# A change to a kernel

A Trainium2 kernel in raw Bass. Each change is traced through the code before it is run; then its result is given, and at the end why.

## The inputs

From the reference program:

~~~python
D_MODEL = 1024
BATCH = 1
SEQ = 256
DEPTH = 1
HEAD_DIM = 64
RWKV_HEADS = D_MODEL // HEAD_DIM
RWKV_WIDTH = RWKV_HEADS * HEAD_DIM
DECAY_LORA = 64
AAA_LORA = 64
GATE_LORA = 160
RWKV_COLS = 3 * RWKV_WIDTH + DECAY_LORA + AAA_LORA + GATE_LORA
GN_EPS = 64e-5
ATTN_PAIRS = ((128, 1), (512, 4), (2048, 16))
ATTN_GROUPS = 3
ATTN_HEADS_PER_GROUP = 4
ATTN_HEADS = ATTN_GROUPS * ATTN_HEADS_PER_GROUP
ATTN_WIDTH = ATTN_HEADS * HEAD_DIM
N_BRANCHES = 2
IN_COLS = RWKV_COLS + 3 * ATTN_WIDTH + N_BRANCHES * D_MODEL
D_FF = 2816
RMS_EPS = 1e-6
NEG_INF = -1e30
DEPTH_2 = 2
CTX_LEN = 256
GRID_W = 64
NORM_EPS = 1e-6
ML_HEADS = 4
ML_DK = 256
ML_DV = 256
ML_W = ML_HEADS * ML_DV
ML_CHUNK = 128
DA_HEADS = 8
DA_DH = 64
DA_DV = 2 * DA_DH
DA_QK_W = DA_HEADS * 2 * DA_DH
DA_V_W = DA_HEADS * DA_DV
Q_BLOCK = 128
ROPE_BASE = 10000.0
FN_GROUPS = 4
FN_GC = 256
FN_W = FN_GROUPS * FN_GC
N_BRANCH = 3
D_FF_2 = -(-8 * D_MODEL // (3 * 256)) * 256
D_IN = sum(IN_SPLITS)
def setup_inputs(seed=0):
    out = dict(first_inputs(seed))
    for name, value in second_inputs(seed + 1).items():
        if name != "x":
            out[name + "_2"] = value
    return out
def setup_inputs(seed=0):
    import zlib
    import numpy as np
    out = dict(_drawn_inputs(seed))
    spreads = {}
    factors = {'b_gate': 4.469,
     'rwkv_w2': 8.0,
     'rwkv_a0': 5.036,
     'rwkv_k_k': 2.939,
     'rwkv_ln_b': 8.0,
     'attn_q_norm': 8.0,
     'attn_k_norm': 8.0,
     'norm_g_2': 5.396,
     'ml_head_g_2': 8.0,
     'da_lam_2': 3.852,
     'da_head_g_2': 8.0,
     'final_g_2': 2.789}
    for name, (base, spread) in spreads.items():
        noise = np.random.default_rng([zlib.crc32(name.encode()), seed]).standard_normal(out[name].shape)
        drawn = base * np.exp(spread * noise) if base else spread * noise
        out[name] = __import__('jax').numpy.asarray(drawn.astype(out[name].dtype))
    for name, factor in factors.items():
        out[name] = (out[name] * factor).astype(out[name].dtype)
    return out
~~~

## The kernel

This version passes the check below. Parts that the changes do not touch are left out, as marked.

~~~python
import math
from contextlib import ExitStack
import concourse.bass as bass
from concourse import mybir
F32 = mybir.dt.float32
ALU = mybir.AluOpType
ACT = mybir.ActivationFunctionType
AX = mybir.AxisListType
P = 128
D = 1024
KT = D // P
T = 256
FF = 2816
FT = FF // P
SLOTS = 3
SLAB = 32 * P
# ... lines 17 to 24 left out
    def add(name, slabs, done, act, dve, down=False):
# ... lines 26 to 45 left out
    for la in range(2):
# ... lines 47 to 65 left out
        self.act_end = act0 + slabs * act
# ... lines 67 to 83 left out
ST, ORDER = make_stages()
# ... lines 85 to 99 left out
class Tally:
# ... lines 101 to 103 left out
    def at(self, name):
# ... lines 105 to 109 left out
    def wait(self, name, k=1):
        self.n[name] = self.n.get(name, 0) + k
        self.eng.wait_ge(self.sems[name], self.at(name))
    def step(self, ins):
        ins.then_inc(self.sems[self.own], 1)
        self.wait(self.own)
    def out(self, ins, name):
        ins.then_inc(self.sems[name], 1)
        self.wait(name)
# ... lines 119 to 129 left out
PCOL = {}
# ... lines 131 to 135 left out
    for la in range(2):
# ... lines 137 to 147 left out
C2 = {"ml": 0, "dft_t": 1792, "dft_c": 2816, "cos": 3840, "sin": 4096, "perm": 4352}
C2_N = 4480
CHUNK_WORDS = 2560
def program(nc, x_in, ctx_in, wide_in, down_in, par_in, const_in, const1_in, const2_in, out, dbg=None):
    with ExitStack() as ctx:
        sem_names = [
            "landed0", "landed1", "landed2", "loads", "block2_free", "consts2", "out_done",
            "tile_done", "act_out", "dve_out", "silu_ready",
            "act_steps", "dve_steps",
            "squares_ready", "sums_ready", "means_ready", "roots_ready", "h_ready", "x_ready",
            "shift_staged", "shift_done", "lora_ready", "rwkv_in_ready", "rwkv_mid",
# ... lines 159 to 165 stand in the diff
        def sb(name, n):
            return ctx.enter_context(nc.sbuf_tensor(name, [P, n], F32))
        ring = sb("weights", SLOTS * SLAB)
        par = sb("params", NPAR)
        com = sb("common", C_COMMON)
        C = sb("masks", max(C2_N, C1_N + CHUNK_WORDS))
        X = sb("x_T", KT * 2 * T)
        H = sb("h_T", KT * 2 * T)
        G = sb("merged_T", KT * 2 * T)
        A = sb("arena", 20480)
# ... lines 176 to 179 left out
        bank = [ctx.enter_context(nc.psum_tensor(f"bank{b}", [P, 512], F32)) for b in range(8)]
        ident, ones, pair = com[:, 0:128], com[:, 128:256], com[:, 256:384]
        def pc(name, k=0, n=1):
            base = PCOL[name][0]
# ... lines 184 to 191 left out
        X2, H2, G2 = tiles(X, 0, KT, 2 * T), tiles(H, 0, KT, 2 * T), tiles(G, 0, KT, 2 * T)
        HALF = KT * T
        def wtile(st, j, q, n=P):
            base = st.slot(j) * SLAB + q * P
# ... lines 196 to 203 left out
        lam = small[:, 256:260]
        stat = small[:, 260:400]
# ... lines 206 to 210 left out
        def ml_keys(d, q):
            if q < 2:
                own = list(range(0, q + 1)) if d == 0 else list(range(q, 2))
                return own + [2, 3]
            return list(range(2, q + 1)) if d == 0 else list(range(q, 4))
        def token_outputs_back(t, transpose, base, qtiles, nf):
            y = tiles(A, base, 4, D)
            t.wait("dve_for_pe")
            for k in range(nf):
                if k >= 4:
                    t.wait("dve_for_pe")
                for q in range(qtiles):
                    last = transpose(bank[4 + k % 4][:, q * P:(q + 1) * P], y[:, q, k * P:(k + 1) * P])
                last.then_inc(S["pe_for_dve"], 1)
            t.wait("dve_for_pe", 4)
# ... lines 226 to 229 left out
        ROWS_NCM = A[:, 18448:18960]
        ROWS_EM = A[:, 18960:19472]
        ROWS_1 = A[:, 19472:19984]
        ML_COLS = A[:, 19984:20048].rearrange("p (n c d h) -> p n c d h", n=2, c=4, d=2)
        small_c = cond[:, :].rearrange("p (k s) -> p k s", k=KT)
        lam_in = small[:, 16:18]
        Y_ML = 12304
# ... lines 237 to 242 stand in the diff
        @block.sync
        def _(sp):
# ... lines 245 to 247 left out
            sp.dma_start(C[:, 0:C1_N], const1_in).then_inc(S["loads"], 16)
            for n, st in enumerate(ORDER):
                if st.name == "l0_ml_q":
                    sp.wait_ge(S["block2_free"], 1)
                    sp.dma_start(C[:, 0:C2_N], const2_in).then_inc(S["consts2"], 16)
                    sp.dma_start(H2[:, :, T:], ctx_in).then_inc(S["consts2"], 16)
                def load(j, i, st=st):
                    if st.slab0 + j >= SLOTS:
                        sp.wait_ge(S["tile_done"], used_by(st.slab0 + j - SLOTS) + i * SLOTS * st.done)
                    src = (wide_in, st.wide0) if st.words == SLAB else (down_in, st.down0)
                    base = st.slot(j) * SLAB
                    k = src[1] + j + i * SLOTS
                    view = src[0][bass.ds(k, 1)].rearrange("a p n -> (a p) n")
                    sp.dma_start(ring[:, base:base + st.words], view).then_inc(S[f"landed{st.slot(j)}"], 16)
                over_slabs(sp, st.slabs, load, SLOTS)
        @block.tensor
        def _(pe):
            t = Tally(pe, S, None)
            mm = nc.tensor.matmul
            def matmul(out, lhsT, rhs, start=True, stop=True):
                return mm(out, lhsT, rhs, start=start, stop=stop, skip_group_check=True)
            def transpose(out, in_):
                return nc.tensor.transpose(out, in_, ident[0:in_.shape[0], 0:in_.shape[0]])
            def enter(st):
                if st.act0:
                    pe.wait_ge(S["act_out"], st.act0)
# ... lines 274 to 277 left out
            def project(st, rhs, n, kt=KT, drains=None):
                enter(st)
                def body(j, i):
                    arrived(st, j, i)
                    for c in range(4):
                        if j >= 1:
                            name, pos = drains[c]
                            per = st.act if name == "act_out" else st.dve
                            base = st.act0 if name == "act_out" else st.dve0
                            pe.wait_ge(S[name], base + per * (j - 1) + pos + 1 + i * (SLOTS * per))
                        for k in range(kt):
                            last = matmul(bank[c][:, 0:n], wtile(st, j, c * kt + k), rhs(k), start=k == 0, stop=k == kt - 1)
                        last.then_inc(S["tile_done"], 1)
                over_slabs(pe, st.slabs, body, 1)
            by_act = [("act_out", c) for c in range(4)]
            by_dve = [("dve_out", c) for c in range(4)]
            by_pairs = [("dve_out", c % 2) for c in range(4)]
            def project_tokens(st, lhs, n_tok, width, groups=4):
                enter(st)
                for j in range(st.slabs):
                    arrived(st, j)
                    for q in range(n_tok):
                        if j >= 1:
                            name = "act_out" if st.act else "dve_out"
                            base, per = (st.act0, st.act) if st.act else (st.dve0, st.dve)
                            pe.wait_ge(S[name], base + per * (j - 1) + q + 1)
                        for k in range(KT):
                            last = matmul(bank[q][:, 0:width], lhs(k, q), wtile(st, j, 0, KT * width)[:, k * width:(k + 1) * width],
                                          start=k == 0, stop=k == KT - 1)
                        last.then_inc(S["tile_done"], 1)
# ... lines 308 to 326 left out
                    last.then_inc(S["tile_done"], 1)
# ... lines 328 to 346 left out
                last.then_inc(S["tile_done"], 1)
# ... lines 348 to 366 left out
                    last.then_inc(S["tile_done"], 1)
# ... lines 368 to 395 left out
                    last.then_inc(S["tile_done"], 1)
# ... lines 397 to 482 left out
            t.wait("dve_for_pe")
# ... lines 484 to 487 left out
            last.then_inc(S["pe_for_dve"], 1)
# ... lines 489 to 491 left out
            project(ST["dil_qk"], lambda k: H1[:, k], T, drains=by_act)
            project_tokens(ST["dil_v"], lambda k, q: H1[:, k, q * P:(q + 1) * P], 2, 384)
            for half in range(2):
                if half == 0:
                    t.wait("act_for_pe")
                else:
                    t.wait("dve_for_pe")
                for b in range(3):
                    src = A[:, 7680 + (3 * half + b) * 512:7680 + (3 * half + b + 1) * 512]
                    last = matmul(bank[4 + b][:, :], pair, src)
                last.then_inc(S["pe_for_dve"], 1)
            t.wait("dve_for_pe")
            y1 = tiles(A, 13824, 2, 768)
            def dil_scores(h):
                if h >= 2:
                    t.wait("probs_in")
                rows = slice(64 * (h % 2), 64 * (h % 2) + 64)
# ... lines 509 to 522 stand in the diff
                for q in range(2):
                    for k in range(2):
# ... lines 525 to 535 stand in the diff
            for q in range(2):
                for b in range(2):
                    for c in range(3):
                        last = transpose(bank[4 + 2 * q + b][:, c * P:(c + 1) * P], y1[:, q, (3 * b + c) * P:(3 * b + c + 1) * P])
            last.then_inc(S["pe_for_dve"], 1)
            merge("dil", H1, tiles(A, 0, 6, T), T, kt=6)
            pe.wait_ge(S["dve_out"], ST["mix_out"].dve0)
            t.wait("dve_for_pe")
            project(ST["mix_out"], lambda k: G1[:, k], T, drains=by_dve)
# ... lines 545 to 547 left out
            for la in range(2):
                nq = 2 * T if la == 0 else T
                p = f"l{la}_"
                qtiles = nq // P
# ... lines 552 to 565 stand in the diff
                        last = transpose(bank[5 + n][:, c * P:(c + 1) * P], rows_gi_em(n)[:, c * P:(c + 1) * P])
                last.then_inc(S["pe_for_dve"], 1)
# ... lines 568 to 613 stand in the diff
                    return (0, 4) if q < 2 else (2, 4)
                def da_scores(n):
                    h, q = units[n]
                    k0, k1 = keys_of(q)
                    if n >= 2:
                        t.wait("probs_in")
                    for m in range(2):
# ... lines 621 to 647 stand in the diff
                merge(p + "da", H2, tiles(A, 0, KT, 2 * T), nq)
                project_tokens(ST[p + "fn"], lambda k, q: H2[:, k, q * P:(q + 1) * P], qtiles, 512)
                pe.wait_ge(S["act_out"], ST[p + "fn"].act_end)
# ... lines 651 to 676 left out
                t.wait("dve_for_pe")
                project(ST[p + "out"], lambda k: G2[:, k, 0:nq], nq, drains=by_dve)
# ... lines 679 to 682 left out
        def _(act):
            t = Tally(act, S, "act_steps")
            af = nc.scalar.activation
            def tiles_of(st, body):
                def one(j, i):
                    for c in range(st.act):
                        act.wait_ge(S["tile_done"], st.done0 + st.done * j + c + 1 + i * (SLOTS * st.done))
                        ins = body(c, j, i)
                        ins.then_inc(S["act_out"], 1)
                        act.wait_ge(S["act_out"], st.act0 + st.act * j + c + 1 + i * (SLOTS * st.act))
                over_slabs(act, st.slabs, one, 0)
# ... lines 694 to 700 left out
            def ffn(name, width):
                st = ST[name + "_up"]
                base = silu_count[0]
# ... lines 704 to 706 left out
                        act.wait_ge(S["tile_done"], st.done0 + 4 * j + c + 1 + i * (4 * SLOTS))
# ... lines 708 to 712 left out
            def merge(name, width, bias=None, gates_at=16384):
                gt = tiles(A, gates_at, 4, 2 * T)
                for half in range(2):
                    st = ST[f"{name}_gate{half}"]
                    act.wait_ge(S["dve_out"], st.dve0)
                    tiles_of(st, lambda c, j, i: af(gt[:, c, 0:width], bank[c][:, 0:width], ACT.Sigmoid,
                                                    bias=pc(bias[0], bias[1] + 4 * half + c) if bias else 0.0))
# ... lines 720 to 730 left out
                        act.wait_ge(S["tile_done"], st.done0 + st.done * j + c + 1)
# ... lines 732 to 741 left out
            for q in range(24):
                j, c = q // 3, q % 3
                act.wait_ge(S["tile_done"], st.done0 + q + 1)
                src = bank[q % 4][:, 0:T]
# ... lines 746 to 752 left out
            act.wait_ge(S["act_out"], st.act_end)
            t.wait("dve_for_act")
# ... lines 755 to 761 left out
            t.wait("dve_for_act")
            t.out(af(slot(sBH), slot(sL), ACT.Exp), "act_for_dve")
            t.wait("dve_for_act")
            t.out(af(slot(sKH), slot(sL), ACT.Exp, scale=-1.0), "act_for_dve")
            t.wait("dve_for_act")
# ... lines 767 to 774 left out
                act.wait_ge(S["tile_done"], ada_st.done0 + j + 1 + i * SLOTS)
# ... lines 776 to 786 left out
            t.wait("dve_for_act")
# ... lines 788 to 792 left out
            for j in range(3):
                for c in range(4):
                    act.wait_ge(S["tile_done"], st.done0 + 4 * j + c + 1)
                    af(qk[:, 4 * j + c], bank[c][:, 0:T], ACT.Copy).then_inc(S["act_out"], 1)
            act.wait_ge(S["act_out"], st.act_end)
            t.out(af(A[:, 7680:10752], A[:, 3072:6144], ACT.Square), "act_for_pe")
# ... lines 799 to 813 stand in the diff
            merge("dil", T, bias=("b_gate", 8))
            norm(X1, T)
            ffn("ffn2", T)
            for la in range(2):
                nq = 2 * T if la == 0 else T
                qtiles = nq // P
                p = f"l{la}_"
                t.wait("pe_for_act")
                t.out(af(lam[:, 0:2], bank[5][:, 0:2], ACT.Exp), "act_for_dve")
# ... lines 823 to 833 stand in the diff
                t.step(af(ROWS_L, ROWS_L, ACT.Exp, scale=-1.0))
# ... lines 835 to 846 stand in the diff
                t.out(af(stat[:, 16:32], stat[:, 0:16], ACT.Sqrt), "act_for_dve")
                o_gate = tiles(A, 4096, KT, 2 * T)
                tiles_of(ST[p + "ml_o"], lambda c, j, i: af(o_gate[:, 4 * j + c, 0:nq], bank[c][:, 0:nq], ACT.Sigmoid))
                merge(p + "ml", nq)
                act.wait_ge(S["dve_out"], ST[p + "da_q"].dve0)
                tiles_of(ST[p + "da_q"], lambda c, j, i: af(qT[:, 4 * j + c, 0:nq], bank[c][:, 0:nq], ACT.Copy))
# ... lines 853 to 869 stand in the diff
                t.out(af(stat[:, 64:96], stat[:, 32:64], ACT.Sqrt), "act_for_dve")
                merge(p + "da", nq)
# ... lines 872 to 889 left out
            t.wait("dve_for_act")
# ... lines 891 to 893 left out
        def _(dve):
            t = Tally(dve, S, "dve_steps")
            tt, ts, stt = nc.vector.tensor_tensor, nc.vector.tensor_scalar, nc.vector.scalar_tensor_tensor
            mul, add, sub = ALU.mult, ALU.add, ALU.subtract
            def tiles_of(st, body, cs=(0, 1, 2, 3)):
                def one(j, i):
                    for n, c in enumerate(cs):
                        dve.wait_ge(S["tile_done"], st.done0 + st.done * j + c + 1 + i * (SLOTS * st.done))
                        ins = body(n, j, i)
                        ins.then_inc(S["dve_out"], 1)
                        dve.wait_ge(S["dve_out"], st.dve0 + st.dve * j + n + 1 + i * (SLOTS * st.dve))
                over_slabs(dve, st.slabs, one, 0)
# ... lines 906 to 931 left out
            def ffn(name, x, width, gate=None):
                st = ST[name + "_up"]
                base = silu_count[0]
                tmp = tiles(A, FT * 2 * T, 2, width)
                def one(j, i):
                    for c in range(2):
                        dve.wait_ge(S["tile_done"], st.done0 + 4 * j + 2 + c + 1 + i * (4 * SLOTS))
                        dve.wait_ge(S["silu_ready"], base + 2 * j + c + 1 + i * (2 * SLOTS))
                        dst = A[:, bass.ds((2 * j + c) * width + i * (2 * SLOTS * width), width)]
# ... lines 941 to 946 left out
                    dve.wait_ge(S["tile_done"], st.done0 + j + 1)
# ... lines 948 to 964 left out
                        dve.wait_ge(S["tile_done"], st.done0 + c + 1)
# ... lines 966 to 972 left out
            def say(name):
                t.out(nc.vector.memset(stat[0:1, 139:140], 0.0), name)
# ... lines 975 to 1021 left out
            t.out(nc.vector.tensor_copy(d3, e_last), "dve_for_act")
# ... lines 1023 to 1059 left out
            with dve.Fori(0, NCH // 2) as i:
              t.loop(i, {"gram_psum": 2, "gram_ready": 2, "tok_ready": 2, "pow_psum": 14, "pow_ready": 14, "scan_psum": 2,
                         "u_ready": 2, "o_psum": 2, "s_ready": 2, "chunk_free": 2, "dve_steps": 28, "ada_psum": 3, "ada_free": 3})
              for half in range(2):
# ... lines 1064 to 1096 left out
                for g in range(2):
                    t.step(tt(om, bank[2 + g][:, :], head, mul))
                    t.step(nc.vector.tensor_reduce(slot(sL)[:, bass.ds(i * (2 * P) + half * P + g * 64, 64)], om.rearrange("p (h n) -> p n h", h=8),
                                                   axis=AX.X, op=add))
# ... lines 1101 to 1116 left out
            t.wait("act_for_dve")
            t.step(nc.vector.reciprocal(root, root))
            t.out(tt(o3, o3, bc(root, 2, 64), mul), "dve_for_pe")
            t.wait("pe_for_dve")
# ... lines 1121 to 1130 left out
            for j in range(2):
                for q in range(2):
                    dve.wait_ge(S["tile_done"], st.done0 + 2 * j + q + 1)
                    copy(v1[:, q, j * 384:(j + 1) * 384], bank[q][:, 0:384]).then_inc(S["dve_out"], 1)
            dve.wait_ge(S["dve_out"], st.dve_end)
            for half in range(2):
                t.wait("pe_for_dve")
                for b in range(3):
                    dst = A[:, 15360 + b * 512:15360 + (b + 1) * 512]
# ... lines 1140 to 1146 left out
                t.wait("act_for_dve")
                rs = A[:, 15360:16896]
                t.step(nc.vector.reciprocal(rs, rs))
                qkf = A[:, 3072 + half * 1536:3072 + (half + 1) * 1536]
# ... lines 1151 to 1173 stand in the diff
            t.step(nc.vector.tensor_reduce(mx, lse.rearrange("p (g u) -> p u g", g=3), axis=AX.X, op=ALU.max))
            t.out(tt(lse.rearrange("p (g u) -> p g u", g=3), lse.rearrange("p (g u) -> p g u", g=3), bc(mx, 1, 3), sub), "dve_for_act")
            t.wait("act_for_dve")
            t.step(nc.vector.tensor_reduce(mx, lse.rearrange("p (g u) -> p u g", g=3), axis=AX.X, op=add))
# ... lines 1178 to 1187 left out
            t.wait("pe_for_dve")
# ... lines 1189 to 1205 left out
            for la in range(2):
                nq = 2 * T if la == 0 else T
                qtiles = nq // P
# ... lines 1209 to 1215 left out
                t.wait("act_for_dve")
# ... lines 1217 to 1226 left out
                v2 = A[:, 8192:8192 + 4 * 1028].rearrange("p (s n) -> p s n", n=257)
# ... lines 1228 to 1231 left out
                t.wait("act_for_dve")
# ... lines 1233 to 1250 left out
                t.wait("act_for_dve")
                say("dve_for_pe")
                t.wait("pe_for_dve")
# ... lines 1254 to 1256 left out
                        if not (n == 1 and d == 1):
                            t.step(ins)
                t.out(ins, "dve_for_pe")
# ... lines 1260 to 1293 stand in the diff
                t.step(nc.vector.tensor_reduce(ms, G[:, :].rearrange("p (u n) -> p u n", n=256), axis=AX.X, op=add))
                t.out(ts(ms, ms, 1.0 / 256, EPS, mul, add), "dve_for_act")
                t.wait("act_for_dve")
# ... lines 1297 to 1300 left out
                def outputs_back(gain):
                    for k in range(KT):
                        t.wait("pe_for_dve")
                        t.out(ts(bT[:, k, 0:nq], bank[4 + k % 4][:, 0:nq], gain(k), None, mul), "dve_for_pe")
                outputs_back(lambda k: pc(p + "ml_g", k))
                dve.wait_ge(S["act_out"], ST[p + "ml_o"].act_end)
                o_gate = tiles(A, 4096, KT, 2 * T)
# ... lines 1308 to 1356 stand in the diff
                t.step(nc.vector.tensor_reduce(ms, A[:, 0:4096].rearrange("p (u n) -> p u n", n=P), axis=AX.X, op=add))
                t.out(ts(ms, ms, 1.0 / P, EPS, mul, add), "dve_for_act")
                t.wait("act_for_dve")
# ... lines 1360 to 1372 left out
                        dve.wait_ge(S["tile_done"], st.done0 + 4 * j + c + 1)
# ... lines 1374 to 1477 left out
    for la in range(2):
# ... lines 1479 to 1486 left out
    for la in range(2):
# ... lines 1488 to 1520 left out
    for la in range(2):
# ... lines 1522 to 1553 left out
~~~

## The check

Each version is built for the chip and then run in the instruction-level simulator with its race detector on. The run must end, and the outputs must be finite and agree with the reference within bounds. A version can fail by a data race, a semaphore race, a deadlock, NaN or inf, wrong values, a read of memory that it has not written, or a refusal by the build. The simulator fills memory that was never written with NaN and refuses most reads of bytes that still belong to an earlier tile.

## Change 1, to the kernel above

~~~diff
--- before.py
+++ after.py
@@ -159,7 +159,7 @@
             "pe_for_act", "pe_for_dve", "act_for_pe", "act_for_dve", "dve_for_pe", "dve_for_act",
             "chunk_staged", "tok_psum", "tok_ready", "gram_psum", "gram_ready", "pow_psum", "pow_ready",
             "scan_psum", "u_ready", "o_psum", "s_ready", "chunk_free",
-            "cond_ready", "ada_rows", "ada_psum", "ada_free",
+            "cond_ready", "ml_args", "ml_exps", "ml_weights", "ada_rows", "ada_psum", "ada_free",
             "scores", "probs_in", "probs", "pt_psum", "pt_ready", "pv_psum", "pv_out", "weights_out",
         ]
         S = {n: ctx.enter_context(nc.semaphore(n)) for n in sem_names}
@@ -237,6 +237,16 @@
         def rows_gi_em(n):
             return (ROWS_GI, ROWS_EM)[n]
         ROWS0 = 16400
+        PV_DA = [12 + 8 * 4, 12 + 2 * 8 * 4 + 8 * 2]
+        def DA_P(n, m=0):
+            base = 16384 + (n % 3) * 1024 + m * 512
+            return A[:, base:base + 512]
+        def DIL_P(h):
+            return A[:, 10752 + (h % 3) * 512:10752 + (h % 3) * 512 + 512].rearrange("p (q k) -> p q k", q=2)
+        def DIL_PT(h):
+            return A[:, 12288 + (h % 2) * 512:12288 + (h % 2) * 512 + 512]
+        def DA_PT(n):
+            return A[:, 19456 + (n % 2) * 512:19456 + (n % 2) * 512 + 512]
         def G_SQ(la):
             return A[:, 0:4096]
         block = ctx.enter_context(nc.Block())
@@ -509,14 +519,14 @@
                 for q in range(2):
                     last = matmul(bank[h % 2][:, q * T:(q + 1) * T], qk[rows, h // 2, q * P:(q + 1) * P], qk[rows, 6 + h // 2])
                 last.then_inc(S["scores"], 1)
-            def dil_values(h):
-                pr = A[:, 10752 + (h % 2) * 512:10752 + (h % 2) * 512 + 512].rearrange("p (q k) -> p q k", q=2)
-                pt = A[:, 11776 + (h % 2) * 512:11776 + (h % 2) * 512 + 512].rearrange("p (q k) -> p q k", q=2)
+            def dil_turn(h):
                 t.wait("probs")
                 for q in range(2):
                     for k in range(2):
-                        last = transpose(bank[4 + h % 2][:, (2 * q + k) * P:(2 * q + k + 1) * P], pr[:, q, k * P:(k + 1) * P])
+                        last = transpose(bank[4 + h % 2][:, (2 * q + k) * P:(2 * q + k + 1) * P], DIL_P(h)[:, q, k * P:(k + 1) * P])
                 last.then_inc(S["pt_psum"], 1)
+            def dil_values(h):
+                pt = DIL_PT(h).rearrange("p (q k) -> p q k", q=2)
                 t.wait("pt_ready")
                 if h >= 2:
                     t.wait("pv_out")
@@ -525,11 +535,13 @@
                         last = matmul(bank[6 + h % 2][:, q * 64:(q + 1) * 64], pt[:, q, k * P:(k + 1) * P], v1[:, k, h * 64:(h + 1) * 64],
                                       start=k == 0, stop=k == 1)
                 last.then_inc(S["pv_psum"], 1)
-            for h in range(12):
-                dil_scores(h)
-                if h:
-                    dil_values(h - 1)
-            dil_values(11)
+            for h in range(15):
+                if h < 12:
+                    dil_scores(h)
+                if 2 <= h < 14:
+                    dil_turn(h - 2)
+                if h >= 3:
+                    dil_values(h - 3)
             t.wait("probs_in", 2)
             t.wait("pv_out", 2)
             t.wait("dve_for_pe")
@@ -552,14 +564,14 @@
                 t.wait("dve_for_pe")
                 matmul(bank[5][:, 0:2], ones[0:64, :], lam_in[0:64, :]).then_inc(S["pe_for_act"], 1)
                 norm_sums(2 * T)
-                project(ST[p + "ml_q"], lambda k: H2[:, k, 0:nq], nq, drains=by_act)
-                project(ST[p + "ml_k"], lambda k: H2[:, k], 2 * T, drains=by_act)
-                project_tokens(ST[p + "ml_v"], lambda k, q: H2[:, k, q * P:(q + 1) * P], 4, 512)
                 t.wait("dve_for_pe")
                 gw = tiles(G, 0, KT, P)
                 for k in range(KT):
                     last = matmul(bank[4][:, :], gw[:, k], H2[:, k], start=k == 0, stop=k == KT - 1)
                 last.then_inc(S["pe_for_act"], 1)
+                project(ST[p + "ml_q"], lambda k: H2[:, k, 0:nq], nq, drains=by_act)
+                project(ST[p + "ml_k"], lambda k: H2[:, k], 2 * T, drains=by_act)
+                project_tokens(ST[p + "ml_v"], lambda k, q: H2[:, k, q * P:(q + 1) * P], 4, 512)
                 t.wait("dve_for_pe")
                 for n in range(2):
                     for c in range(4):
@@ -568,46 +580,62 @@
                 t.wait("dve_for_pe")
                 qT, kT = tiles(A, 0, KT, 2 * T), tiles(A, 4096, KT, 2 * T)
                 v2 = A[:, 8192:8192 + 4 * 1028].rearrange("p (s n) -> p s n", s=4)
+                def ml_shift_row(h, d):
+                    r = 64 * d + h
+                    matmul(bank[d][:, 0:nq], ident[:, r:r + 1].to_broadcast([P, P]), ROWS_NCM[:, 0:nq]).then_inc(S["scores"], 1)
+                def ml_scores(h, s):
+                    for kk in range(2):
+                        last = matmul(bank[4 + s][:, 0:nq], kT[:, 2 * h + kk, s * P:(s + 1) * P], qT[:, 2 * h + kk, 0:nq],
+                                      start=kk == 0, stop=kk == 1)
+                    last.then_inc(S["scores"], 1)
+                def ml_values(h, d):
+                    at = G[:, d * 2048:(d + 1) * 2048].rearrange("p (s q) -> p s q", s=4)
+                    for q in range(qtiles):
+                        keys = ml_keys(d, q)
+                        if (h, d) != (0, 0) or q >= 2:
+                            t.wait("pv_out")
+                        for n, s in enumerate(keys):
+                            last = matmul(bank[2 + q % 2][:, 0:257], at[:, s, q * P:(q + 1) * P], v2[:, s, h * 257:(h + 1) * 257],
+                                          start=n == 0, stop=n == len(keys) - 1)
+                        last.then_inc(S["pv_psum"], 1)
+                pe.wait_ge(S["act_out"], ST[p + "ml_v"].act_end)
+                ml_shift_row(0, 0)
+                for s in range(4):
+                    ml_scores(0, s)
+                ml_shift_row(0, 1)
                 for h in range(4):
-                    if h:
-                        t.wait("dve_for_pe")
+                    t.wait("ml_weights", 4)
+                    ml_values(h, 0)
+                    if h < 3:
+                        ml_shift_row(h + 1, 0)
                     for s in range(4):
-                        for kk in range(2):
-                            last = matmul(bank[4 + s][:, 0:nq], kT[:, 2 * h + kk, s * P:(s + 1) * P], qT[:, 2 * h + kk, 0:nq],
-                                          start=kk == 0, stop=kk == 1)
-                    for d in range(2):
-                        r = 64 * d + h
-                        last = matmul(bank[d][:, 0:nq], ident[:, r:r + 1].to_broadcast([P, P]), ROWS_NCM[:, 0:nq])
-                    last.then_inc(S["scores"], 1)
-                    for d in range(2):
-                        at = G[:, d * 2048:(d + 1) * 2048].rearrange("p (s q) -> p s q", s=4)
-                        t.wait("probs")
-                        for q in range(qtiles):
-                            keys = ml_keys(d, q)
-                            if (h, d) != (0, 0) or q >= 2:
-                                t.wait("pv_out")
-                            for n, s in enumerate(keys):
-                                last = matmul(bank[2 + q % 2][:, 0:257], at[:, s, q * P:(q + 1) * P], v2[:, s, h * 257:(h + 1) * 257],
-                                              start=n == 0, stop=n == len(keys) - 1)
-                            last.then_inc(S["pv_psum"], 1)
+                        t.wait("ml_weights")
+                        if h < 3:
+                            ml_scores(h + 1, s)
+                    if h < 3:
+                        ml_shift_row(h + 1, 1)
+                    ml_values(h, 1)
                 t.wait("pv_out", 2)
                 token_outputs_back(t, transpose, 12304, qtiles, 8)
                 enter(ST[p + "ml_o"])
                 project(ST[p + "ml_o"], lambda k: H2[:, k, 0:nq], nq, drains=by_act)
                 merge(p + "ml", H2, tiles(A, 0, KT, 2 * T), nq)
+                perm = C[:, C2["perm"]:C2["perm"] + P]
+                def rotate(name, src, first):
+                    pe.wait_ge(S["act_out"], ST[p + name].act_end)
+                    for n in range(4):
+                        if n >= 2 or not first:
+                            t.wait("dve_for_pe")
+                        for c in range(2):
+                            last = matmul(bank[4 + n % 2][:, c * T:(c + 1) * T], perm, src[:, 2 * n + c, 0:T])
+                        last.then_inc(S["pe_for_dve"], 1)
                 project(ST[p + "da_q"], lambda k: H2[:, k, 0:nq], nq, drains=by_act)
+                rotate("da_q", qT, True)
                 project(ST[p + "da_k"], lambda k: H2[:, k], 2 * T, drains=by_act)
+                rotate("da_k", kT, False)
                 project_tokens(ST[p + "da_v"], lambda k, q: H2[:, k, q * P:(q + 1) * P], 4, 512)
+                t.wait("dve_for_pe", 2)
                 pe.wait_ge(S["act_out"], ST[p + "da_v"].act_end)
-                perm = C[:, C2["perm"]:C2["perm"] + P]
-                for n in range(8):
-                    src = (qT, kT)[n // 4]
-                    if n >= 2:
-                        t.wait("dve_for_pe")
-                    for c in range(2):
-                        last = matmul(bank[4 + n % 2][:, c * T:(c + 1) * T], perm, src[:, 2 * (n % 4) + c, 0:T])
-                    last.then_inc(S["pe_for_dve"], 1)
-                t.wait("dve_for_pe", 2)
                 v3 = tiles(A, 8192, 4, D)
                 units = [(h, q) for h in range(8) for q in range(qtiles)]
                 def keys_of(q):
@@ -621,27 +649,31 @@
                         rows = slice(64 * m, 64 * m + 64)
                         last = matmul(bank[4 * m + n % 2][:, 0:(k1 - k0) * P], qT[rows, h, q * P:(q + 1) * P], kT[rows, h, k0 * P:k1 * P])
                     last.then_inc(S["scores"], 1)
+                def da_turn(n):
+                    h, q = units[n]
+                    k0, k1 = keys_of(q)
+                    t.wait("probs")
+                    pr = DA_P(n)
+                    for k in range(k1 - k0):
+                        last = transpose(bank[2 + n % 2][:, k * P:(k + 1) * P], pr[:, k * P:(k + 1) * P])
+                    last.then_inc(S["pt_psum"], 1)
                 def da_values(n):
                     h, q = units[n]
                     k0, k1 = keys_of(q)
-                    t.wait("probs")
-                    pr = A[:, 16384 + (n % 2) * 1024:16384 + (n % 2) * 1024 + 512]
-                    pt = A[:, 18432 + (n % 2) * 512:18432 + (n % 2) * 512 + 512]
-                    for k in range(k1 - k0):
-                        last = transpose(bank[2 + n % 2][:, k * P:(k + 1) * P], pr[:, k * P:(k + 1) * P])
-                    last.then_inc(S["pt_psum"], 1)
                     t.wait("pt_ready")
                     if n >= 2:
                         t.wait("pv_out")
                     for k in range(k1 - k0):
-                        last = matmul(bank[6 + n % 2][:, 0:P], pt[:, k * P:(k + 1) * P], v3[:, k0 + k, h * P:(h + 1) * P],
+                        last = matmul(bank[6 + n % 2][:, 0:P], DA_PT(n)[:, k * P:(k + 1) * P], v3[:, k0 + k, h * P:(h + 1) * P],
                                       start=k == 0, stop=k == k1 - k0 - 1)
                     last.then_inc(S["pv_psum"], 1)
-                for n in range(len(units)):
-                    da_scores(n)
-                    if n:
-                        da_values(n - 1)
-                da_values(len(units) - 1)
+                for n in range(len(units) + 3):
+                    if n < len(units):
+                        da_scores(n)
+                    if 2 <= n < len(units) + 2:
+                        da_turn(n - 2)
+                    if n >= 3:
+                        da_values(n - 3)
                 t.wait("probs_in", 2)
                 t.wait("pv_out", 2)
                 token_outputs_back(t, transpose, 12288, qtiles, 8)
@@ -799,15 +831,22 @@
             for _ in range(2):
                 t.wait("dve_for_act")
                 t.out(af(A[:, 15360:16896], A[:, 15360:16896], ACT.Sqrt), "act_for_dve")
-            for h in range(12):
-                pr = A[:, 10752 + (h % 2) * 512:10752 + (h % 2) * 512 + 512].rearrange("p (q k) -> p q k", q=2)
-                t.wait("weights_out")
-                for q in range(2):
-                    ins = af(pr[:, q], pr[:, q], ACT.Exp, bias=stat[:, 24 + 2 * h + q:25 + 2 * h + q],
-                             accum_out=stat[:, 48 + 2 * h + q:49 + 2 * h + q])
-                    if q == 0:
-                        t.step(ins)
-                t.out(ins, "probs")
+            for n in range(14):
+                if n < 12:
+                    h = n
+                    t.wait("weights_out")
+                    for q in range(2):
+                        ins = af(DIL_P(h)[:, q], DIL_P(h)[:, q], ACT.Exp, bias=stat[:, 24 + 2 * h + q:25 + 2 * h + q],
+                                 accum_out=stat[:, 48 + 2 * h + q:49 + 2 * h + q])
+                        if q == 0:
+                            t.step(ins)
+                    t.out(ins, "probs")
+                if n >= 2:
+                    h = n - 2
+                    t.wait("pt_psum")
+                    if h >= 2:
+                        act.wait_ge(S["pv_psum"], h - 1)
+                    t.out(af(DIL_PT(h), bank[4 + h % 2][:, :], ACT.Copy), "pt_ready")
             t.out(af(stat[:, 0:24], stat[:, 48:72], ACT.Ln), "act_for_dve")
             t.wait("dve_for_act")
             t.out(af(stat[:, 0:24], stat[:, 0:24], ACT.Exp), "act_for_dve")
@@ -823,11 +862,6 @@
                 norm(X2, 2 * T)
                 qT, kT = tiles(A, 0, KT, 2 * T), tiles(A, 4096, KT, 2 * T)
                 t.wait("dve_for_act")
-                tiles_of(ST[p + "ml_q"], lambda c, j, i: af(qT[:, 4 * j + c, 0:nq], bank[c][:, 0:nq], ACT.Copy))
-                tiles_of(ST[p + "ml_k"], lambda c, j, i: af(kT[:, 4 * j + c], bank[c][:, :], ACT.Copy, scale=1.0 / 16))
-                v2 = A[:, 8192:8192 + 4 * 1028].rearrange("p (s h n) -> p s h n", s=4, h=4)
-                tiles_of(ST[p + "ml_v"], lambda c, j, i: af(v2[:, c, 2 * j:2 * j + 2, 0:256],
-                                                            bank[c][:, :].rearrange("p (h n) -> p h n", h=2), ACT.Copy))
                 t.wait("pe_for_act")
                 t.step(af(ROWS_X, bank[4][:, :], ACT.Identity, bias=pc(p + "gate_b")))
                 t.step(af(ROWS_L, ROWS_X, ACT.Abs))
@@ -835,12 +869,17 @@
                 t.out(af(ROWS_L, ROWS_L, ACT.Ln, bias=1.0), "act_for_dve")
                 t.wait("dve_for_act")
                 t.out(af(ROWS_EM, ROWS_EM, ACT.Exp), "act_for_dve")
+                tiles_of(ST[p + "ml_q"], lambda c, j, i: af(qT[:, 4 * j + c, 0:nq], bank[c][:, 0:nq], ACT.Copy))
+                tiles_of(ST[p + "ml_k"], lambda c, j, i: af(kT[:, 4 * j + c], bank[c][:, :], ACT.Copy, scale=1.0 / 16))
+                v2 = A[:, 8192:8192 + 4 * 1028].rearrange("p (s h n) -> p s h n", s=4, h=4)
+                tiles_of(ST[p + "ml_v"], lambda c, j, i: af(v2[:, c, 2 * j:2 * j + 2, 0:256],
+                                                            bank[c][:, :].rearrange("p (h n) -> p h n", h=2), ACT.Copy))
                 for h in range(4):
                     for d in range(2):
                         at = G[:, d * 2048:(d + 1) * 2048].rearrange("p (s q) -> p s q", s=4)
                         for s in range(4):
-                            t.wait("dve_for_act")
-                            t.out(af(at[:, s, 0:nq], at[:, s, 0:nq], ACT.Exp), "act_for_dve")
+                            t.wait("ml_args")
+                            t.out(af(at[:, s, 0:nq], at[:, s, 0:nq], ACT.Exp), "ml_exps")
                 t.wait("dve_for_act")
                 t.out(af(G[:, :], A[:, Y_ML:Y_ML + 4096], ACT.Square), "act_for_dve")
                 t.wait("dve_for_act")
@@ -853,17 +892,25 @@
                 tiles_of(ST[p + "da_k"], lambda c, j, i: af(kT[:, 4 * j + c], bank[c][:, :], ACT.Copy))
                 v3 = tiles(A, 8192, 4, D)
                 tiles_of(ST[p + "da_v"], lambda c, j, i: af(v3[:, c, j * 512:(j + 1) * 512], bank[c][:, :], ACT.Copy))
-                t.wait("dve_for_act")
-                for n in range(8 * qtiles):
-                    w = 512 if n % qtiles < 2 else 256
-                    t.wait("weights_out")
-                    for m in range(2):
-                        pr = A[:, 16384 + (n % 2) * 1024 + m * 512:16384 + (n % 2) * 1024 + m * 512 + w]
-                        ins = af(pr, bank[4 * m + n % 2][:, 0:w], ACT.Exp, scale=0.125, bias=stat[:, 4 * (n % 2) + m:4 * (n % 2) + m + 1],
-                                 accum_out=stat[:, 4 * (n % 2) + 2 + m:4 * (n % 2) + 3 + m])
-                        if m == 0:
-                            t.step(ins)
-                    t.out(ins, "probs_in")
+                n_units = 8 * qtiles
+                for n in range(n_units + 2):
+                    if n < n_units:
+                        w = 512 if n % qtiles < 2 else 256
+                        t.wait("weights_out")
+                        sc = stat[:, 4 * (n % 3):4 * (n % 3) + 4]
+                        for m in range(2):
+                            ins = af(DA_P(n, m)[:, 0:w], bank[4 * m + n % 2][:, 0:w], ACT.Exp, scale=0.125, bias=sc[:, m:m + 1],
+                                     accum_out=sc[:, 2 + m:3 + m])
+                            if m == 0:
+                                t.step(ins)
+                        t.out(ins, "probs_in")
+                    if n >= 2:
+                        k = n - 2
+                        w = 512 if k % qtiles < 2 else 256
+                        t.wait("pt_psum")
+                        if k >= 2:
+                            act.wait_ge(S["pv_psum"], PV_DA[la] + k - 1)
+                        t.out(af(DA_PT(k)[:, 0:w], bank[2 + k % 2][:, 0:w], ACT.Copy), "pt_ready")
                 t.wait("dve_for_act")
                 t.out(af(G_SQ(la), A[:, 12288:16384], ACT.Square), "act_for_dve")
                 t.wait("dve_for_act")
@@ -1151,23 +1198,20 @@
                 t.out(stt(qkf, qkf, pc("q_norm" if half == 0 else "k_norm"), rs, mul, mul), "dve_for_pe")
             y1 = tiles(A, 13824, 2, 768)
             def dil_in(h):
-                pr = A[:, 10752 + (h % 2) * 512:10752 + (h % 2) * 512 + 512]
+                pr = A[:, 10752 + (h % 3) * 512:10752 + (h % 3) * 512 + 512]
                 t.wait("scores")
-                if h >= 2:
-                    pass
+                if h >= 3:
+                    t.wait("pt_ready")
                 t.out(tt(pr, bank[h % 2][:, :], C[:, C1["dil"] + (h // 4) * 512:C1["dil"] + (h // 4) * 512 + 512], add), "probs_in")
                 t.step(nc.vector.tensor_reduce(stat[:, 72 + 2 * h:74 + 2 * h], pr.rearrange("p (q k) -> p q k", q=2), axis=AX.X, op=ALU.max))
                 t.out(ts(stat[:, 24 + 2 * h:26 + 2 * h], stat[:, 72 + 2 * h:74 + 2 * h], -1.0, None, mul), "weights_out")
-            def dil_out(h):
-                t.wait("pt_psum")
-                t.out(copy(A[:, 11776 + (h % 2) * 512:11776 + (h % 2) * 512 + 512], bank[4 + h % 2][:, :]), "pt_ready")
-                t.wait("pv_psum")
-                t.out(copy(y1[:, :, h * 64:(h + 1) * 64], bank[6 + h % 2][:, 0:128].rearrange("p (q n) -> p q n", q=2)), "pv_out")
-            for h in range(12):
-                dil_in(h)
-                if h:
-                    dil_out(h - 1)
-            dil_out(11)
+            for h in range(15):
+                if h < 12:
+                    dil_in(h)
+                if h >= 3:
+                    k = h - 3
+                    t.wait("pv_psum")
+                    t.out(copy(y1[:, :, k * 64:(k + 1) * 64], bank[6 + k % 2][:, 0:128].rearrange("p (q n) -> p q n", q=2)), "pv_out")
             t.wait("act_for_dve")
             lse, mx = stat[:, 0:24], stat[:, 96:104]
             t.step(tt(lse, lse, stat[:, 72:96], add))
@@ -1260,34 +1304,39 @@
                 y2 = tiles(A, Y_ML, 4, D)
                 if nq < 2 * T:
                     t.step(nc.vector.memset(A[:, Y_ML + 2048:Y_ML + 4096], 0.0))
-                def num_out(h, d):
-                    for q in range(qtiles):
-                        t.wait("pv_psum")
-                        b = bank[2 + q % 2]
-                        den = stat[:, 100:101]
-                        t.step(ts(den, b[:, 256:257], -1.0, None, mul))
-                        t.step(stt(den, b[:, 256:257], ML_COLS[:, 1, q, d, h:h + 1], den, ALU.max, ALU.max))
-                        t.step(nc.vector.reciprocal(den, den))
-                        dst = y2[:, q, h * 256:(h + 1) * 256]
+                def num_out(h, d, q):
+                    t.wait("pv_psum")
+                    b = bank[2 + q % 2]
+                    den = stat[:, 100:101]
+                    t.step(ts(den, b[:, 256:257], -1.0, None, mul))
+                    t.step(stt(den, b[:, 256:257], ML_COLS[:, 1, q, d, h:h + 1], den, ALU.max, ALU.max))
+                    t.step(nc.vector.reciprocal(den, den))
+                    dst = y2[:, q, h * 256:(h + 1) * 256]
+                    if d == 0:
+                        t.out(ts(dst, b[:, 0:256], den, None, mul), "pv_out")
+                    else:
+                        t.out(stt(dst, b[:, 0:256], den, dst, mul, add), "pv_out")
+                def ml_arg(h, d, s):
+                    at = G[:, d * 2048 + s * 512:d * 2048 + s * 512 + nq]
+                    m0 = C2["ml"] + 896 * d + 384 - s * P
+                    t.out(stt(at, bank[d][:, 0:nq], ML_COLS[:, 0, s, d, h:h + 1], C[:, m0:m0 + nq], add, ALU.min), "ml_args")
+                blocks = [(h, d) for h in range(4) for d in range(2)]
+                for n, (h, d) in enumerate(blocks):
+                    t.wait("scores")
+                    ml_arg(h, d, 0)
+                    ml_arg(h, d, 1)
+                    for s in range(4):
+                        if s < 2:
+                            ml_arg(h, d, s + 2)
+                        t.wait("ml_exps")
                         if d == 0:
-                            t.out(ts(dst, b[:, 0:256], den, None, mul), "pv_out")
-                        else:
-                            t.out(stt(dst, b[:, 0:256], den, dst, mul, add), "pv_out")
-                for h in range(4):
-                    t.wait("scores")
-                    for d in range(2):
-                        at = G[:, d * 2048:(d + 1) * 2048].rearrange("p (s q) -> p s q", s=4)
-                        for s in range(4):
-                            mask = C[:, C2["ml"] + 896 * d + 384 - s * P:C2["ml"] + 896 * d + 384 - s * P + nq]
-                            t.out(stt(at[:, s, 0:nq], bank[d][:, 0:nq], ML_COLS[:, 0, s, d, h:h + 1], mask, add, ALU.min), "dve_for_act")
-                            t.wait("act_for_dve")
-                            ins = tt(at[:, s, 0:nq], at[:, s, 0:nq], bank[4 + s][:, 0:nq], mul)
-                            if s < 3:
-                                t.step(ins)
-                        t.out(ins, "probs")
-                        num_out(h, d)
-                    if h < 3:
-                        say("dve_for_pe")
+                            t.wait("scores")
+                        at = G[:, d * 2048 + s * 512:d * 2048 + s * 512 + nq]
+                        t.out(tt(at, at, bank[4 + s][:, 0:nq], mul), "ml_weights")
+                        if n and s < qtiles:
+                            num_out(*blocks[n - 1], s)
+                for q in range(qtiles):
+                    num_out(3, 1, q)
                 say("dve_for_act")
                 t.wait("act_for_dve")
                 ms, rt = stat[:, 0:16], stat[:, 16:32]
@@ -1308,49 +1357,43 @@
                 t.out(tt(bT[:, :, 0:nq], bT[:, :, 0:nq], o_gate[:, :, 0:nq], mul), "dve_for_pe")
                 merge(p + "ml", G2, nq, True)
                 qT, kT = tiles(A, 0, KT, 2 * T), tiles(A, 4096, KT, 2 * T)
-                dve.wait_ge(S["act_out"], ST[p + "da_v"].act_end)
                 for n in range(8):
+                    if n % 4 == 0:
+                        dve.wait_ge(S["act_out"], ST[p + ("da_q", "da_k")[n // 4]].act_end)
                     x2 = (qT, kT)[n // 4][:, 2 * (n % 4):2 * (n % 4) + 2, 0:T]
                     t.wait("pe_for_dve")
                     tmp = tiles(A, 16384, 2, T)
                     t.step(tt(tmp, bank[4 + n % 2][:, :].rearrange("p (a t) -> p a t", a=2), bc(C[:, C2["sin"]:C2["sin"] + T], 1, 2), mul))
                     t.step(tt(x2, x2, bc(C[:, C2["cos"]:C2["cos"] + T], 1, 2), mul))
                     t.out(tt(x2, x2, tmp, add), "dve_for_pe")
-                say("dve_for_act")
                 units = [(h, q) for h in range(8) for q in range(qtiles)]
                 y3 = tiles(A, 12288, 4, D)
                 if nq < 2 * T:
                     t.step(nc.vector.memset(A[:, 12288 + 2048:12288 + 4096], 0.0))
                 def da_in(n):
                     w = 512 if units[n][1] < 2 else 256
-                    st_ = stat[:, 4 * (n % 2):4 * (n % 2) + 4]
+                    sc = stat[:, 4 * (n % 3):4 * (n % 3) + 4]
                     t.wait("scores")
                     for m in range(2):
-                        t.step(nc.vector.tensor_reduce(st_[:, m:m + 1], bank[4 * m + n % 2][:, 0:w], axis=AX.X, op=ALU.max))
-                    t.out(ts(st_[:, 0:2], st_[:, 0:2], -0.125, None, mul), "weights_out")
+                        t.step(nc.vector.tensor_reduce(sc[:, m:m + 1], bank[4 * m + n % 2][:, 0:w], axis=AX.X, op=ALU.max))
+                    t.out(ts(sc[:, 0:2], sc[:, 0:2], -0.125, None, mul), "weights_out")
                 def da_mid(n):
                     w = 512 if units[n][1] < 2 else 256
-                    st_ = stat[:, 4 * (n % 2):4 * (n % 2) + 4]
-                    p0 = A[:, 16384 + (n % 2) * 1024:16384 + (n % 2) * 1024 + w]
-                    p1 = A[:, 16384 + (n % 2) * 1024 + 512:16384 + (n % 2) * 1024 + 512 + w]
+                    sc = stat[:, 4 * (n % 3):4 * (n % 3) + 4]
+                    p0, p1 = DA_P(n, 0)[:, 0:w], DA_P(n, 1)[:, 0:w]
                     t.wait("probs_in")
-                    t.step(nc.vector.reciprocal(st_[:, 2:4], st_[:, 2:4]))
-                    t.step(tt(st_[:, 3:4], st_[:, 3:4], lam[:, 2:3], mul))
-                    t.step(ts(p1, p1, st_[:, 3:4], None, mul))
-                    t.out(stt(p0, p0, st_[:, 2:3], p1, mul, add), "probs")
-                def da_out(n):
-                    h, q = units[n]
-                    w = 512 if q < 2 else 256
-                    t.wait("pt_psum")
-                    t.out(copy(A[:, 18432 + (n % 2) * 512:18432 + (n % 2) * 512 + w], bank[2 + n % 2][:, 0:w]), "pt_ready")
-                    t.wait("pv_psum")
-                    t.out(copy(y3[:, q, h * P:(h + 1) * P], bank[6 + n % 2][:, 0:P]), "pv_out")
-                da_in(0)
-                for n in range(len(units)):
-                    da_mid(n)
-                    if n + 1 < len(units):
-                        da_in(n + 1)
-                    da_out(n)
+                    t.step(nc.vector.reciprocal(sc[:, 2:4], sc[:, 2:4]))
+                    t.step(ts(p1, p1, sc[:, 3:4], lam[:, 2:3], mul, mul))
+                    t.out(stt(p0, p0, sc[:, 2:3], p1, mul, add), "probs")
+                for n in range(len(units) + 3):
+                    if n < len(units):
+                        da_in(n)
+                    if 1 <= n < len(units) + 1:
+                        da_mid(n - 1)
+                    if n >= 3:
+                        h, q = units[n - 3]
+                        t.wait("pv_psum")
+                        t.out(copy(y3[:, q, h * P:(h + 1) * P], bank[6 + (n - 3) % 2][:, 0:P]), "pv_out")
                 say("dve_for_act")
                 t.wait("act_for_dve")
                 ms, rt = stat[:, 32:64], stat[:, 64:96]
~~~

### Trace

1. Hunks in order.
   - Semaphores: `ml_args`, `ml_exps`, `ml_weights` are added.
   - Helpers: `PV_DA`, `DA_P` (three slots, A 16384..19456), `DIL_P` (three slots, 10752..12288), `DIL_PT` (12288..13312), `DA_PT` (19456..20480).
   - PE dilated attention: turn and values are split, at lags 2 and 3; banks 0/1, 4/5, 6/7.
   - PE ml: the gate matmul (bank 4) moves ahead of the ml projections; the head loop is pipelined on banks 0, 1, 2/3 and 4..7.
   - PE da: the rotation is split per projection; turn and values use lags 2 and 3.
   - ACT: it takes over the `pt_ready` copies, the gate work comes first, and `ml_args`/`ml_exps` replace the `*_for_*` pair. The `dve_for_act` wait before da goes.
   - DVE: `dil_out`, `da_out`, the three `say("dve_for_pe")` and the da `say("dve_for_act")` go; `num_out` becomes per q; da scalars use three slots.

2. Dilated P slots. Slot h%3 is rewritten by `dil_in(h)`. For h=3 DVE waits `pt_ready` at 1, so ACT has copied turn 0 and PE has read slot 0. At h=11 the wait is 9, copy 8, same slot 2. The reuse is ordered. DVE waits nine times and never again on that name, so no later count is skewed.

3. Dilated PT and banks. ACT copy h waits `pv_psum` >= h-1, which means values(h-2) is complete, the last reader of slot h%2. Turn(h) rewrites bank 4+h%2: in PE order values(h-2) precedes it, and that waited `pt_ready` h-1, copy h-2. `dil_scores(h)` waits `probs_in` h-1, the add of h-2 that read bank h%2. Values(h) waits `pv_out` h-1. PE's drains are 10+2 on both names. DIL_PT ends at 13312, below `y1` at 13824.

4. Could the dilated pipeline stall? PE trip 2 is scores(2) (needs add 0), then turn(0) (needs exp 0). ACT trip 2 is exp(2), then copy(0). PE trip 3 runs values(0) after copy 0; DVE trip 3 waits copy 0, then values 0. Copy 1 on ACT trip 3 comes after exp(3), which needs `dil_in(3)`, which needs only copy 0. The last trips, 12 to 14, drain without new scores. No cycle.

5. Gate moved ahead. ACT waits `pe_for_act`, computes L, signals DVE, waits, computes EM, then starts the tiles. PE passes the gate matmul and enters `project(ml_q)`, held by `act_out` drains until ACT gets there. The visible DVE waits, `act_for_dve` twice and then `say("dve_for_pe")`, come before its `pe_for_dve`, so DVE needs no projection. Lines 1209 to 1250 are partly left out, as is `norm_sums`; the printed order shows no dependence on the tiles. Rows at 16400 and up do not touch qT, kT or v2 (ending at 12304). Bank 4 is next written by `ml_scores`, after ACT's later `ml_v.act_end`.

6. ml `scores` counts. PE increments: shift(0,0)=1, scores(0,s)=2..5, shift(0,1)=6, shift(1,0)=7, scores(1,s)=8..11, shift(1,1)=12. DVE waits: block (0,0) 1 then 2..5; (0,1) 6; (1,0) 7 then 8..11; (1,1) 12. They agree, 24 per layer on each side.

7. ml banks. Shift(h+1,0) writes bank 0 after `t.wait("ml_weights", 4)` has reached 8h+4; all four `ml_arg(h,0)` precede that. Scores(h+1,s) writes bank 4+s after weight 8h+5+s, block (h,1), whose multiply was the second and last reader. Shift(h+1,1) follows all four of those. Banks 2/3: value v waits `pv_out` v-1, the drain of v-2; 30+2 waits for la=0, 14+2 for la=1. Since the Trainium skill makes concurrent use of a bank by two engines an error, each pair was checked; every one has a semaphore.

8. ml weights buffer G. `ml_arg(h+1,0)` overwrites G[0:2048], read by values(h,0). DVE called `num_out((h,0),q)` for every q within block (h,1), each waiting `pv_psum`, so the reads are over. For la=1 with two q tiles this happens at s=0 and 1. The d=1 half is the same one block later. ACT's exp order (h,d,s) matches the order of `ml_arg`, 0,1,2,3.

9. Is there an ml cycle? Block (h,1), s=0: weight, then num_out of (h,0) q 0; PE already has four weights. Value q=2 waits drain q=0, given at s=0; DVE asks for q=2 at s=2. Block (h+1,0) needs shift and scores that PE issues before values(h,1); its num_outs need values(h,1), after weights (h,1), already given. No cycle. The removed three `say("dve_for_pe")` match PE's three removed `if h` waits.

10. Rotation. PE waits on `dve_for_pe`: 0,0,1,1 in the first call, four in the second, then 2: eight, matching eight DVE outs. DVE waits `da_q` then `da_k` `act_end`. ACT's `da_q` tiles need no DVE rotation; its `da_k` tiles need, through PE, only the first two DVE outs, which wait for `da_q` alone. Banks 4/5 are kept apart from the projections on 0..3.

11. da slots. Exp n writes DA_P slot n%3; on ACT trip n-1 copy n-3 waited `pt_psum`, so transposes of n-3 are done, and its P1 read ended before `probs`. The scalars of n-3 are covered by `probs` before turn(n-3), which precedes scores(n) on PE. The dropped `dve_for_act` is replaced by `weights_out`, which follows all rotation and its tmp at 16384.

12. da PT and absolute counts. `PV_DA`: 12 dilated + 4*2*4 = 44; for la=1, 44 + 32 da + 4*2*2 = 92 = 12+64+16. Both agree. Copy k waits base+k-1, values(k-2). DA_PT ends at 20480, the arena's end. It covers ROWS_1 and ML_COLS, dead after ml in that layer by the printed lines; where ROWS_1 is filled is left out. DVE's own `probs` wait is met early by the 12 ACT increments, but no DVE access relies on it: PE waits its own full count. `ts(p1, ..., sc[:, 3:4], lam[:, 2:3], mul, mul)` has two fp32 pointer scalars, the shared dtype that the Trainium skill asks for.

13. da cycle: ACT copy n-2 needs turn(n-2), after scores(n) (needs exp n-2) and `da_mid(n-2)` on DVE trip n-1. Values(n-3) needs copy n-3 on ACT trip n-1. It drains.

14. Weighed up: no fault follows from printed lines. The riskiest new access is the reuse of G and banks 4..7 across heads, closed by `t.wait("ml_weights")` and the per-q `pv_psum` waits; the remainder is left-out lines around the gate and ROWS_1. The forecast is a pass.

Verdict before the run: it passes the check (chance of passing: 80 in 100).

### Result

The version passed the check.

## Why change 1 passed

A near version failed with a data race:

~~~text
PsumBankConflict: PSUM bank conflict (core 0): PE WRITE(bank0) and the earlier Activation READ(bank0) both use PSUM bank 0, partitions 0-31, and nothing orders them: the earlier instruction is Activation instruction #268 and engine PE is only synchronized with Activation instructions through #267.
Prior Instruction I-7447 : ACT Activation wait:S[tile_done]>=256 out=[dt.float32@arena_set+8706:[[20480, 128], [257, 2], [1, 256]]] in=[dt.float32@bank0_set:[[512, 128], [1, 512]], 0, 1, 0] func=ActivationFunctionType.Copy  update:S[act_out]++1
[cut]
~~~

From that version to this one:

~~~diff
--- before.py
+++ after.py
@@ -599,4 +599,5 @@
                                           start=n == 0, stop=n == len(keys) - 1)
                         last.then_inc(S["pv_psum"], 1)
+                pe.wait_ge(S["act_out"], ST[p + "ml_v"].act_end)
                 ml_shift_row(0, 0)
                 for s in range(4):
@@ -635,4 +636,5 @@
                 project_tokens(ST[p + "da_v"], lambda k, q: H2[:, k, q * P:(q + 1) * P], 4, 512)
                 t.wait("dve_for_pe", 2)
+                pe.wait_ge(S["act_out"], ST[p + "da_v"].act_end)
                 v3 = tiles(A, 8192, 4, D)
                 units = [(h, q) for h in range(8) for q in range(qtiles)]
~~~

The place most easily broken is the first `ml_shift_row(0, 0)`, which writes `bank[0]`, against ACT's copies out of the `ml_v` projection.

In the kernel before the change ACT ran `tiles_of(ST[p + "ml_v"], ...)` before the gate work, so `act_for_dve`, then DVE's `say("dve_for_pe")`, carried those copies to PE. The change moves the gate work first: that chain now ends before any tile copy, and no printed DVE wait covers them in time for `ml_shift_row(0, 0)`.

`pe.wait_ge(S["act_out"], ST[p + "ml_v"].act_end)` restores the order, covering every copy before bank 0 is rewritten.

The near version lacks that line and the like wait for `da_v`. Its message names a PE write of bank 0 and an ACT copy to offset 8706 = 8192 + 2*257 with the pattern `[257, 2], [1, 256]`: slab 1, c = 0 of `ml_v`, the last reader of bank 0. PE is synchronized only through #267, just before the copy, #268; `project_tokens` waits for slab j - 1 only, never for the last slab. The PE instruction is cut from the message, but by the printed lines the first PE write of bank 0 after those copies is `ml_shift_row(0, 0)`.

The deciding rule is in the message: two engines' uses of one bank need an order. The Trainium skill's PSUM page agrees: two engines in one bank and quadrant at once raise a hardware error. Nothing here was run on a chip.

The trace in hindsight. Steps 5 to 9 carried the pass, but the riskiest place was nearly missed.

Step 5 cites `ml_v.act_end` only for bank 4; the bank it must guard first is bank 0, for `ml_shift_row(0, 0)`. Step 7 says "each pair was checked; every one has a semaphore", yet the trace lists no pair of ACT's last `ml_v` copy out of bank 0 with that first write; the pair exists and is closed by the added wait.

The counts recompute: 24 `scores`, 30+2 and 14+2 `pv_out`, `PV_DA` 44 and 92.

Step 12 says DA_PT "covers ROWS_1 and ML_COLS"; it also takes the last 16 words of ROWS_EM (19456..19472).

Steps 5 and 12 rested on left-out lines (DVE's gate work, the ROWS_1 fill); the pass settles those for the simulator.

To carry over. When work that carried a cross-engine signal is moved ahead of a projection, check which remaining wait still orders the projection's last PSUM reads before the next matmul into the same bank.
